# A change to a kernel

A Trainium2 kernel in Tile. Each change is traced through the code before it is run; then its result is given, and at the end why.

## The inputs

From the reference program:

~~~python
D_MODEL = 1024
BATCH = 1
SEQ = 256
DEPTH = 1
MEM_LEN = 256
NSA_HEADS = 8
NSA_GROUPS = 2
NSA_HPG = NSA_HEADS // NSA_GROUPS
NSA_DH = D_MODEL // 16
NSA_WIDTH = NSA_HEADS * NSA_DH
KV_WIDTH = NSA_GROUPS * NSA_DH
CMP_LEN = 32
CMP_STRIDE = 16
SEL_BLOCK = 64
SEL_TOP = 16
WINDOW = 512
NSA_QBLOCK = 64
CONV_WIDTH = D_MODEL // 2
CONV_K = 31
GLA_HEADS = 4
GLA_DK = D_MODEL // 16
GLA_DV = D_MODEL // 8
GLA_RANK = 16
GLA_TAU = 16.0
GLA_CHUNK = 64
REL_BUCKETS = 32
REL_MAX_DIST = 128
XA_HEADS = 4
XA_DH = D_MODEL // XA_HEADS
N_EXPERTS = 32
TOP_K = 4
D_EXPERT = D_MODEL
SWIGLU_ALPHA = 1.702
SWIGLU_LIMIT = 7.0
MOE_BLOCK = 128
N_BRANCH = 3
BRANCH_WIDTH = D_MODEL // 2
DEEPNORM_ALPHA = (2 * DEPTH) ** 0.25
DEEPNORM_BETA = (8 * DEPTH) ** -0.25
IN_SIZES = (NSA_WIDTH, 6 * KV_WIDTH, 3 * NSA_HEADS, 2 * CONV_WIDTH,
            GLA_HEADS * GLA_DK, GLA_HEADS * GLA_DK, GLA_HEADS * GLA_DV, GLA_RANK,
            GLA_HEADS * GLA_DV, N_BRANCH * D_MODEL)
~~~

The reference program's inputs, by name, type and shape:

~~~text
x: float32 [1, 256, 1024]
mem: float32 [1, 256, 1024]
rel_bias: float32 [32, 8]
w_in: float32 [1, 1024, 6952]
cmp_pe: float32 [1, 2, 32, 64]
cmp_w1: float32 [1, 2, 32, 64, 64]
cmp_b1: float32 [1, 2, 64]
cmp_w2: float32 [1, 2, 64, 64]
conv_w: float32 [1, 31, 512]
conv_b: float32 [1, 512]
conv_norm_g: float32 [1, 512]
conv_norm_b: float32 [1, 512]
gla_gate_w: float32 [1, 16, 256]
gla_gate_b: float32 [1, 256]
gla_norm_g: float32 [1, 128]
w_branch: float32 [1, 3, 512, 1024]
w_out: float32 [1, 1024, 1024]
xa_wq: float32 [1, 1024, 1024]
xa_wkv: float32 [1, 1024, 2048]
xa_wo: float32 [1, 1024, 1024]
router_w: float32 [1, 1024, 32]
router_b: float32 [1, 32]
expert_w_gu: float32 [1, 32, 1024, 2048]
expert_b_gu: float32 [1, 32, 2048]
expert_w_down: float32 [1, 32, 1024, 1024]
expert_b_down: float32 [1, 32, 1024]
norm_g: float32 [1, 3, 1024]
norm_b: float32 [1, 3, 1024]
~~~

## The kernel

This version passes the check below. Parts that the changes do not touch are left out, as marked.

~~~python
import math
from contextlib import ExitStack
import numpy as np
import concourse.bass as bass
import concourse.tile as tile
from concourse import mybir
import concourse._compat as _compat
def _warn_once_fixed(msg, *args, **kwargs):
    kwargs.pop("level", None)
_compat.warn_once_per_call_stack = _warn_once_fixed
_compat.log.warn_once_per_call_stack = _warn_once_fixed
try:
    bass.log.warn_once_per_call_stack = _warn_once_fixed
except Exception:
    pass
F32 = mybir.dt.float32
F32R = mybir.dt.float32r
I32 = mybir.dt.int32
U32 = mybir.dt.uint32
AF = mybir.ActivationFunctionType
ALU = mybir.AluOpType
AX = mybir.AxisListType
ENG = mybir.EngineType
PSUM = bass.MemoryType.PSUM
DRAM = bass.MemoryType.DRAM
P = 128
S = 256
D = 1024
E = 32
CAP = 64
ALPHA = 2.0 ** 0.25
NEG = -1.0e30
TAPS = 31
NCMP = 15
R0 = 6
RM = 12
class Front:
    def __init__(self, tc, I, dbg):
        self.tc, self.nc, self.I, self.dbg = tc, tc.nc, I, dbg
    def dump(self, name, ap):
        if self.dbg and name in self.dbg:
            self.nc.sync.dma_start(self.dbg[name], ap)
    def copy(self, out, in_, scale=1.0):
        self.nc.scalar.activation(out, in_, AF.Copy, scale=scale)
    def split(self, h, l, src):
        self.copy(h, src)
        self.nc.vector.tensor_sub(l, src, h.bitcast(F32))
    def transpose(self, out, in_):
        k = in_.shape[0]
        self.nc.tensor.transpose(out, in_, self.ident[0:k, 0:k])
    def bank(self):
        return self.ps_s.tile([P, 512], F32, name="s")
    def wslot(self, w, r0, c0, n, pair=False):
        t = self.ring.tile([P, 4, 512], F32, name="w")
        self.nc.sync.dma_start(t[:, :, :n], w[r0:r0 + 512, c0:c0 + n].rearrange("(j p) c -> p j c", p=P))
        h = self.wsp.tile([P, 4, 512], F32R, name="wh")
        l = self.wsp.tile([P, 4, 512], F32R, name="wl")
        if pair:
            for j in range(4):
                hv, lv = (a[:, j, :].rearrange("p (i g d) -> p i g d", i=4, g=2) for a in (h, l))
                self.split(hv, lv, t[:, j, :].rearrange("p (g i d) -> p i g d", g=2, i=4))
        else:
            self.split(h[:, :, :n], l[:, :, :n], t[:, :, :n])
        return h, l
    def project(self, w, c0, n, outs, x, nslots=2, pair=False):
        nc = self.nc
        xh, xl = x
        nb = 1 + max(o[0] for o in outs)
        banks = []
        for b in range(nb):
            bk = self.ps_b.tile([P, 512], F32, name="big")
            banks.append(bk)
        seen = set()
        for s in range(nslots):
            wh, wl = self.wslot(w, s * 512, c0, n, pair)
            for j in range(4):
                kt = s * 4 + j
                last = kt == nslots * 4 - 1
                for o in outs:
                    b, off = o[0], o[1]
                    if o[2] == 'T':
                        ops = ((o[3](wh, j), xh[:, kt, :]), (o[3](wh, j), xl[:, kt, :]), (o[3](wl, j), xh[:, kt, :]))
                        dst = banks[b][:, off:off + S]
                    else:
                        t = o[4]
                        ts = slice(t * P, t * P + P)
                        a, z = o[3]
                        ops = ((xh[:, kt, ts], wh[:, j, a:z]), (xh[:, kt, ts], wl[:, j, a:z]), (xl[:, kt, ts], wh[:, j, a:z]))
                        dst = banks[b][:, off:off + z - a]
                    for i, (l, r) in enumerate(ops):
                        nc.tensor.matmul(dst, l, r, start=(b not in seen), stop=(last and i == 2), skip_group_check=True)
                        seen.add(b)
        return banks
    @staticmethod
    def col(a):
        return lambda w, j: w[:, j, a:a + P]
    def projT(self, w, c0, x, nslots=2, pair=False):
        return self.project(w, c0, 512, [(m // 2, (m % 2) * S, 'T', self.col(m * P)) for m in range(4)], x, nslots, pair)
    def projN(self, w, c0, x, nslots=2):
        return self.project(w, c0, 512, [(t, 0, 'N', (0, 512), t) for t in range(2)], x, nslots)
    def to_T(self, pool, nat, nk, name, nbufs=None):
        h = pool.tile([P, nk, S], F32R, name=name + "h", bufs=nbufs)
        l = pool.tile([P, nk, S], F32R, name=name + "l", bufs=nbufs)
        for k2 in range(nk // 2):
            b = self.bank()
            for k in range(2):
                for t in range(2):
                    self.transpose(b[:, k * S + t * P:k * S + t * P + P],
                                   nat[:, t, (k2 * 2 + k) * P:(k2 * 2 + k) * P + P])
            v = b[:].rearrange("p (k t) -> p k t", k=2)
            self.split(h[:, 2 * k2:2 * k2 + 2, :], l[:, 2 * k2:2 * k2 + 2, :], v)
        return h, l
    def bcast_rows(self, dst, src):
        n = src.shape[-1]
        self.nc.scalar.dma_start(dst, bass.AP(tensor=src.tensor, offset=src.offset, ap=[[0, P], [1, n]]))
    def consts(self, cst):
        nc, I = self.nc, self.I
        self.ident = cst.tile([P, P], F32, name="ident")
        self.ones = cst.tile([P, P], F32, name="ones")
        nc.vector.memset(self.ones[:], 1.0)
        nc.gpsimd.affine_select(out=self.ident[:], in_=self.ones[:], pattern=[[-1, P]], compare_op=ALU.is_equal,
                                fill=0.0, base=0, channel_multiplier=1)
        self.nhalf = cst.tile([P, 8], F32, name="nhalf")
        nc.vector.memset(self.nhalf[:], -0.5)
    def rpow(self, pool, out, in_, eps, n):
        v = pool.tile([P, 8], F32, name="rp")
        self.nc.vector.tensor_scalar_add(v[:, :n], in_, eps)
        self.nc.gpsimd.tensor_tensor(out=out, in0=v[:, :n], in1=self.nhalf[:, :n], op=ALU.pow)
    def norm(self, pool, r, out, gb):
        nc = self.nc
        st = pool.tile([P, 2, 6], F32, name="st")
        for c in range(2):
            nc.vector.bn_stats(st[:, c, :], r[:, c * 512:c * 512 + 512])
        mv = pool.tile([P, 2], F32, name="mv")
        nc.vector.bn_aggr(mv[:], st[:])
        rs = pool.tile([P, 1], F32, name="rs")
        self.rpow(pool, rs[:], mv[:, 1:2], 1e-5, 1)
        nc.vector.tensor_scalar(out, r, mv[:, 0:1], rs[:, 0:1], op0=ALU.subtract, op1=ALU.mult)
        nc.vector.tensor_mul(out, out, gb[:, 0, :])
        nc.vector.tensor_add(out, out, gb[:, 1, :])
    def rel_table(self, pool):
        nc, I = self.nc, self.I
        rel = pool.tile([33, 8], F32, name="rel")
        nc.vector.memset(rel[:], NEG)
        nc.scalar.dma_start(rel[0:32, :], I['rel_bias'])
        oh = pool.tile([33, 512], F32, name="oh")
        nc.scalar.dma_start(oh[:], I['onehot'])
        q = pool.tile([P, 8, 512], F32, name="relq")
        for h in range(8):
            b = self.bank()
            nc.tensor.matmul(b[:], rel[:, h:h + 1].to_broadcast([33, P]), oh[:], start=True, stop=True)
            if h % 2:
                nc.vector.tensor_copy(q[:, h, :], b[:])
            else:
                self.copy(q[:, h, :], b[:])
        skew = self.dram.tile([P, 8, 512], F32, name="skew")
        nc.scalar.dma_start(skew[:], q[:])
        return skew
    def rel_wide(self, wide, skew):
        d = skew[:]
        self.nc.scalar.dma_start(wide[:], bass.AP(tensor=d.tensor, offset=d.offset + 127,
                                                  ap=[[8 * 512 - 1, P], [512, 8], [1, 384]]))
    def conv_in(self, pool):
        nc, I = self.nc, self.I
        w = I['w_in']
        rows = pool.tile([34, 512], F32, name="crow")
# ... lines 167 to 170 left out
        self.cp = cp = pool.tile([P, 4, 34], F32, name="cp")
# ... lines 172 to 175 left out
        u = pool.tile([P, 4, 30 + S], F32, name="cu")
        nc.vector.memset(u[:, :, 0:30], 0.0)
        sg = pool.tile([P, 4, S], F32, name="csg")
# ... lines 179 to 186 left out
    def conv_out(self, pool, opool):
        nc = self.nc
        u, cp = self.cu, self.cp
        y = pool.tile([P, 4, S], F32, name="cy")
# ... lines 191 to 195 left out
        omean = pool.tile([P, P], F32, name="omean")
# ... lines 197 to 201 left out
        sq = pool.tile([P, 4, S], F32, name="csg")
# ... lines 203 to 207 left out
        rs = pool.tile([P, 2], F32, name="crs")
# ... lines 209 to 215 left out
        sg = pool.tile([P, 4, S], F32, name="csg")
        nc.scalar.activation(sg[:], y[:], AF.Sigmoid)
        nc.vector.tensor_mul(y[:], y[:], sg[:])
        h = opool.tile([P, 4, S], F32R, name="boh")
        l = opool.tile([P, 4, S], F32R, name="bol")
        self.split(h[:], l[:], y[:])
        self.dump('conv', y[:])
        return h, l
    def gla_in(self, keep, pool):
        nc, I = self.nc, self.I
        w = I['w_in']
        self.gq = pool.tile([P, 2, S], F32, name="gq")
        self.gk = pool.tile([P, 2, S], F32, name="gk")
# ... lines 229 to 231 left out
        self.gv = pool.tile([P, 2, 512], F32, name="gv")
# ... lines 233 to 235 left out
        gg = pool.tile([P, P], F32, name="gg")
        self.bcast_rows(gg[:], I['gla_norm_g'])
        self.sgr = pool.tile([P, 2, 512], F32, name="sgr")
# ... lines 239 to 244 left out
    def misc_in(self, keep, pool):
        nc, I = self.nc, self.I
        w = I['w_in']
        mw = pool.tile([P, 8, 40], F32, name="mw")
        nc.scalar.dma_start(mw[:, :, 0:16], w[:, 3352:3368].rearrange("(j p) c -> p j c", p=P))
        nc.scalar.dma_start(mw[:, :, 16:40], w[:, 1280:1304].rearrange("(j p) c -> p j c", p=P))
        mh = pool.tile([P, 8, 40], F32R, name="mh")
        ml = pool.tile([P, 8, 40], F32R, name="ml")
# ... lines 253 to 262 left out
        ga = pool.tile([P, 2, 16], F32, name="ga")
        nc.vector.tensor_copy(ga[:], v[:, :, 0:16])
        self.ng = keep.tile([P, 2, 8, 3], F32, name="ng")
# ... lines 266 to 269 left out
        gaT = pool.tile([16, S], F32, name="gaT")
        nc.vector.tensor_copy(gaT[:], b[0:16, 0:S])
        gw = pool.tile([16, S], F32, name="gw")
# ... lines 273 to 276 left out
        z = pool.tile([P, 2, S], F32, name="gz")
        for m in range(2):
            nc.vector.tensor_scalar_add(z[:, m, :], b[:, m * S:m * S + S], self.rowc[:, m:m + 1])
        az = pool.tile([P, 2, S], F32, name="ge")
# ... lines 281 to 284 left out
        self.gB = pool.tile([P, 2, 2, P], F32, name="gB")
# ... lines 286 to 289 left out
    def gla(self, pool, opool):
        nc, I = self.nc, self.I
        lm = pool.tile([P, 6, P], I32, name="lm")
        nc.scalar.dma_start(lm[:], I['levels'])
        at = pool.tile([P, 2, 4, P], F32, name="gat")
        ax = pool.tile([P, 2, 2, P], F32, name="gax")
        nc.vector.memset(at[:], 0.0)
        B = self.gB[:].rearrange("p m t s -> p (m t s)")
        q = self.gq[:].rearrange("p m t -> p (m t)")
        k = self.gk[:].rearrange("p m t -> p (m t)")
        for lev in range(-1, 8):
            if lev < 0:
                L = R = None
            else:
# ... lines 304 to 306 left out
                dd = pool.tile([P, 512], F32, name="gd", bufs=2)
                xx = pool.tile([P, 512], F32, name="gx", bufs=3)
# ... lines 309 to 353 left out
        oc = pool.tile([P, 2, 512], F32, name="goc")
        for t in range(2):
# ... lines 356 to 362 left out
            ss = pool.tile([P, 4], F32, name="gss")
            junk = pool.tile([P, P], F32, name="junk")
# ... lines 365 to 367 left out
            rs = pool.tile([P, 4], F32, name="grs")
# ... lines 369 to 373 left out
        self.dump('gla', oc[:])
        return self.to_T(opool, oc, 4, "bo")
    def nsa_in(self, pool):
        nc, I = self.nc, self.I
        w = I['w_in']
        self.nq = pool.tile([P, 4, S], F32, name="nq")
# ... lines 380 to 382 left out
        pe = pool.tile([16, 2, P], F32, name="pe")
        for kv in range(2):
            nc.scalar.dma_start(pe[:, kv, :], I['cmp_pe'][kv].rearrange("(a b) d -> a (b d)", b=2))
        b = self.bank()
        for kv in range(2):
            self.transpose(b[:, kv * 16:kv * 16 + 16], pe[:, kv, :])
        peT = pool.tile([P, 2, 16], F32, name="peT")
        nc.vector.tensor_copy(peT[:], b[:, 0:32].rearrange("p (a l) -> p a l", a=2))
        b = self.project(w, 512, 512, [(0, 0, 'T', self.col(0)), (0, S, 'T', self.col(P)), (1, 0, 'T', self.col(2 * P)),
                                       (1, S, 'N', (384, 512), 0), (1, S + P, 'N', (384, 512), 1)], self.x)
        self.nk = pool.tile([P, 2, S], F32, name="nk")
        self.nv = pool.tile([P, 2, 2, P], F32, name="nv")
        blk = pool.tile([P, 2, 16, 2, NCMP], F32, name="blk")
        for kv in range(2):
            for g in range(2):
                for lp in range(2):
                    src = b[0][g * 64:g * 64 + 64, kv * S + lp:kv * S + lp + 1]
                    src = bass.AP(tensor=src.tensor, offset=src.offset, ap=[src.ap[0], [2, 16], [16, NCMP]])
                    rr = slice(lp * 64, lp * 64 + 64)
                    nc.vector.tensor_add(blk[rr, kv, :, g, :], src, peT[rr, kv, :, None].to_broadcast([64, 16, NCMP]))
        self.copy(self.nk[:, 0, :], b[1][:, 0:S])
        self.copy(self.nv[:, 0], b[1][:, S:].rearrange("p (t c) -> p t c", t=2))
# ... lines 405 to 407 left out
        w1 = self.ring.tile([P, 2, 16, 64], F32, name="w")
        for kv in range(2):
            nc.sync.dma_start(w1[:, kv], I['cmp_w1'][kv].rearrange("(a b) d e -> (b d) a e", b=2))
        w2 = pool.tile([P, 64], F32, name="cw2")
        nc.scalar.dma_start(w2[:], I['cmp_w2'].rearrange("k d e -> (k d) e"))
        b = self.bank()
        for kv in range(2):
            for a in range(16):
                nc.tensor.matmul(b[kv * 64:kv * 64 + 64, 0:30], w1[:, kv, a, :], blk[:, kv, a].rearrange("p g c -> p (g c)"),
                                 start=(a == 0), stop=(a == 15), skip_group_check=True)
        y = pool.tile([P, 30], F32, name="cmy")
        nc.vector.tensor_scalar_add(y[:], b[:, 0:30], self.rowc[:, 2:3])
        t2 = pool.tile([P, 30], F32, name="cmt")
# ... lines 421 to 433 left out
        self.kc = pool.tile([P, NCMP], F32, name="kc")
        nc.vector.tensor_copy(self.kc[:], b[:, 0:NCMP])
        self.vc = pool.tile([NCMP, P], F32, name="vc")
        nc.vector.tensor_copy(self.vc[:], b2[0:NCMP, 0:P])
    def nsa(self, pool, opool, wide):
        nc = self.nc
        oa = pool.tile([P, 2, 512], F32, name="noa")
        for t in range(2):
            ts = slice(t * P, t * P + P)
            for br in range(3):
                acc = self.bank()
                sums = pool.tile([P, 8], F32, name="nsum")
                for g in range(2):
# ... lines 447 to 451 left out
                    s = pool.tile([P, 4, 16] if br == 0 else [P, 4, S], F32, name="nsc" if br == 0 else "ns", bufs=3)
# ... lines 453 to 462 left out
                    mx = pool.tile([P, 4], F32, name="nmx")
# ... lines 464 to 470 left out
                    for j in range(1 if br == 0 else t + 1):
# ... lines 472 to 475 left out
                        pt = pool.tile([P, 4, P], F32, name="npt", bufs=3)
# ... lines 477 to 486 left out
                cf = pool.tile([P, 8], F32, name="ncf")
# ... lines 488 to 496 left out
                else:
                    tmp = pool.tile([P, 8, 64], F32, name="ntmp")
                    nc.vector.tensor_mul(tmp[:], av, cb)
                    nc.vector.tensor_add(ov, ov, tmp[:])
        self.dump('nsa', oa[:])
        return self.to_T(opool, oa, 4, "bo")
    def merge(self, pool, merged, br, o, first, last, mh, ml):
        nc, I = self.nc, self.I
        for half in range(2):
            g = pool.tile([P, 4, S], F32, name="mg")
# ... lines 507 to 510 left out
            for i in range(2):
# ... lines 512 to 516 left out
                else:
                    nc.vector.tensor_mul(gi, gi, v)
                    nc.vector.tensor_add(merged[:, ms, :], merged[:, ms, :], gi)
                if last:
                    self.split(mh[:, ms, :], ml[:, ms, :], merged[:, ms, :])
    def out_norm(self, pool, w, o, res, out, gb):
# ... lines 523 to 525 left out
        for c in range(4):
            bk = self.ps_b.tile([P, 512], F32, name="big")
# ... lines 528 to 543 left out
    def mem_kv(self, pool, kT, v):
        nc, I = self.nc, self.I
        mem = self.ring.tile([P, 2, D], F32, name="w")
# ... lines 547 to 556 left out
    def xattn(self, pool, x1, kT, v):
        nc, I = self.nc, self.I
        x1T = self.to_T(pool, x1, 8, "xo")
        q = pool.tile([P, 8, S], F32, name="xq")
# ... lines 561 to 564 left out
        pt = pool.tile([P, 4, 2, S], F32, name="xpt")
        for t in range(2):
            ts = slice(t * P, t * P + P)
            p = pool.tile([P, 4, S], F32, name="xp", bufs=2)
            mx = pool.tile([P, 4], F32, name="xmx", bufs=2)
            sm = pool.tile([P, 4], F32, name="xsm", bufs=2)
# ... lines 571 to 584 left out
            for h in range(4):
                nc.vector.tensor_scalar_mul(p[:, h, :], p[:, h, :], sm[:, h:h + 1])
            for mt in range(2):
                b = self.bank()
                for h in range(4):
                    self.transpose(b[:, h * P:h * P + P], p[:, h, mt * P:mt * P + P])
                src = b[:].rearrange("p (h q) -> p h q", h=4)
                if mt:
                    self.copy(pt[:, :, mt, ts], src)
                else:
                    nc.vector.tensor_copy(pt[:, :, mt, ts], src)
        oh = pool.tile([P, 8, S], F32R, name="xoh")
        ol = pool.tile([P, 8, S], F32R, name="xol")
        for h in range(4):
            b = self.bank()
            for dt in range(2):
                for mt in range(2):
                    nc.tensor.matmul(b[:, dt * S:dt * S + S], v[:, mt, h * S + dt * P:h * S + dt * P + P], pt[:, h, mt, :],
                                     start=(mt == 0), stop=(mt == 1))
            self.split(oh[:, 2 * h:2 * h + 2, :], ol[:, 2 * h:2 * h + 2, :], b[:].rearrange("p (k t) -> p k t", k=2))
        return oh, ol
class Moe:
    def __init__(self, f, ring_of):
        self.f, self.nc, self.tc, self.I = f, f.nc, f.tc, f.I
        self.ring_of = ring_of
    def route(self, cst, wk, x2):
        nc, I, f = self.nc, self.I, self.f
        rw = wk.tile([P, 8, E], F32, name="rw", bufs=1)
        nc.scalar.dma_start(rw[:], I['router_w'].rearrange("(j p) e -> p j e", p=P))
        rb = wk.tile([P, E], F32, name="rb", bufs=1)
        f.bcast_rows(rb[:], I['router_b'])
        ioe = cst.tile([P, E], F32, name="ioe")
        nc.gpsimd.iota(ioe[:], pattern=[[1, E]], base=0, channel_multiplier=0, allow_small_or_imprecise_dtypes=True)
        tri = wk.tile([P, P], F32, name="tri", bufs=1)
        nc.gpsimd.affine_select(out=tri[:], in_=f.ones[:], pattern=[[1, P]], compare_op=ALU.is_gt, fill=0.0, base=0,
                                channel_multiplier=-1)
        xT = wk.tile([P, 8, S], F32, name="x2T", bufs=1)
        for k2 in range(4):
            b = f.bank()
            for k in range(2):
                for t in range(2):
                    f.transpose(b[:, k * S + t * P:k * S + t * P + P], x2[:, t, (k2 * 2 + k) * P:(k2 * 2 + k) * P + P])
            src = b[:].rearrange("p (k t) -> p k t", k=2)
            if k2 % 2:
                nc.vector.tensor_copy(xT[:, 2 * k2:2 * k2 + 2, :], src)
            else:
                f.copy(xT[:, 2 * k2:2 * k2 + 2, :], src)
        self.G = G = cst.tile([P, 2, E], F32, name="G")
        M = wk.tile([P, 2, E], F32, name="M", bufs=1)
        for t in range(2):
            b = f.bank()
            for kt in range(8):
                nc.tensor.matmul(b[:, 0:E], xT[:, kt, t * P:t * P + P], rw[:, kt, :], start=(kt == 0), stop=(kt == 7))
            lg = wk.tile([P, E], F32, name="lg")
            nc.vector.tensor_add(lg[:], b[:, 0:E], rb[:])
            m8 = wk.tile([P, 8], F32, name="m8")
            nc.vector.max(m8[:], lg[:])
            i8 = wk.tile([P, 8], U32, name="i8")
            nc.vector.max_index(i8[:], m8[:], lg[:])
            fi = wk.tile([P, 4], F32, name="fi")
            nc.vector.tensor_copy(fi[:], i8[:, 0:4])
            nm = wk.tile([P, 1], F32, name="nm")
            nc.vector.tensor_scalar_mul(nm[:], m8[:, 0:1], -1.0)
            ex = wk.tile([P, 4], F32, name="ex")
            sm = wk.tile([P, 1], F32, name="sm")
            nc.scalar.activation(ex[:], m8[:, 0:4], AF.Exp, bias=nm[:, 0:1], accum_out=sm[:])
            nc.vector.reciprocal(sm[:], sm[:])
            nc.vector.tensor_scalar_mul(ex[:], ex[:], sm[:, 0:1])
            for k in range(4):
                if k == 0:
                    nc.vector.tensor_scalar(G[:, t, :], ioe[:], fi[:, 0:1], ex[:, 0:1], op0=ALU.is_equal, op1=ALU.mult)
                    nc.vector.tensor_scalar(M[:, t, :], ioe[:], fi[:, 0:1], None, op0=ALU.is_equal)
                else:
                    tg = wk.tile([P, E], F32, name="tg")
                    nc.vector.tensor_scalar(tg[:], ioe[:], fi[:, k:k + 1], ex[:, k:k + 1], op0=ALU.is_equal, op1=ALU.mult)
                    nc.vector.tensor_add(G[:, t, :], G[:, t, :], tg[:])
                    nc.vector.scalar_tensor_tensor(M[:, t, :], ioe[:], fi[:, k:k + 1], M[:, t, :], op0=ALU.is_equal, op1=ALU.add)
        self.posm = posm = cst.tile([P, 2, E], F32, name="posm")
        b = f.bank()
        nc.tensor.matmul(b[:, 0:E], tri[:], M[:, 0, :], start=True, stop=True)
        nc.tensor.matmul(b[:, E:2 * E], tri[:], M[:, 1, :], start=True, stop=False)
        nc.tensor.matmul(b[:, E:2 * E], f.ones[:], M[:, 0, :], start=False, stop=True)
        nc.tensor.matmul(b[0:1, 2 * E:3 * E], f.ones[:, 0:1], M[:, 0, :], start=True, stop=False)
        nc.tensor.matmul(b[0:1, 2 * E:3 * E], f.ones[:, 0:1], M[:, 1, :], start=False, stop=True)
        nc.vector.tensor_scalar_add(posm[:], b[:, 0:2 * E].rearrange("p (t e) -> p t e", t=2), 1.0)
        nc.vector.tensor_mul(posm[:], posm[:], M[:])
        nc.vector.tensor_scalar_add(posm[:], posm[:], -1.0)
        self.cnt = cst.tile([1, E], I32, name="cnt")
        nc.vector.tensor_copy(self.cnt[:], b[0:1, 2 * E:3 * E])
    def load(self, e):
        W = []
        for k in range(8):
            w = self.ring_of()
            self.nc.sync.dma_start(w[:].rearrange("p a b -> p (a b)"), self.I['expert_w_gu'][e, k * P:k * P + P, :])
            W.append(w[:].rearrange("p a b -> p (a b)"))
        for k in range(4):
            w = self.ring_of()
            self.nc.sync.dma_start(w[:].rearrange("p a b -> p (a b)").rearrange("p (j d) -> p j d", j=2),
                                   self.I['expert_w_down'][e, k * 2 * P:(k + 1) * 2 * P, :].rearrange("(j p) d -> p j d", p=P))
            W.append(w[:].rearrange("p a b -> p (a b)"))
        return W
    def setup(self, cst, wk, pm, y, x2h, x2l):
        nc, I, f = self.nc, self.I, self.f
        self.y, self.wk, self.pm, self.x2h, self.x2l = y, wk, pm, x2h, x2l
        self.io = cst.tile([P, CAP], F32, name="io")
        nc.gpsimd.iota(self.io[:], pattern=[[1, CAP]], base=0, channel_multiplier=0, allow_small_or_imprecise_dtypes=True)
        self.bg = cst.tile([P, 2 * D], F32, name="bg")
        nc.gpsimd.memset(self.bg[:], 0.0)
        nc.scalar.dma_start(self.bg[0:E, :], I['expert_b_gu'])
        bd = wk.tile([P, D], F32, name="bd", bufs=1)
        nc.gpsimd.memset(bd[:], 0.0)
        nc.scalar.dma_start(bd[0:E, :], I['expert_b_down'])
        GT = wk.tile([P, 2, P], F32, name="GT", bufs=1)
        nc.gpsimd.memset(GT[:], 0.0)
        b = pm.tile([P, 512], F32, name="m")
        for t in range(2):
            f.transpose(b[0:E, t * P:t * P + P], self.G[:, t, :])
        nc.vector.tensor_copy(GT[0:E], b[0:E, 0:S].rearrange("p (t q) -> p t q", t=2))
        for t in range(2):
            for c in range(2):
                nc.tensor.matmul(y[:, t, c, :], GT[:, t, :], bd[:, c * 512:c * 512 + 512], start=True, stop=False,
                                 skip_group_check=True)
    def block(self, e, blk, W, last):
        nc, f, wk, pm, y = self.nc, self.f, self.wk, self.pm, self.y
        pe = wk.tile([P, 2, CAP], F32R, name="pe")
        for t in range(2):
            nc.vector.tensor_scalar(pe[:, t, :], self.io[:], float(CAP * blk), self.posm[:, t, e:e + 1], op0=ALU.add,
                                    op1=ALU.is_equal)
        pf = pe[:].bitcast(F32)
        pg = wk.tile([P, 2, 2, CAP], F32, name="pg")
        for t in range(2):
            nc.vector.tensor_scalar_mul(pg[:, t], pf[:, t, None, :].to_broadcast([P, 2, CAP]), self.G[:, t, e:e + 1])
        b = pm.tile([P, 512], F32, name="m")
        for t in range(2):
            f.transpose(b[:, t * P:t * P + P], pg[:, t].rearrange("p a s -> p (a s)"))
        pgT = wk.tile([P, 2, P], F32, name="pgT")
        f.copy(pgT[:], b[:, 0:S].rearrange("p (t q) -> p t q", t=2))
        b = pm.tile([P, 512], F32, name="m")
        for d in range(8):
            ds_ = slice(d * P, d * P + P)
            for i, (x, t) in enumerate(((self.x2h, 0), (self.x2l, 0), (self.x2h, 1), (self.x2l, 1))):
                nc.tensor.matmul(b[:, d * CAP:d * CAP + CAP], x[:, t, ds_], pe[:, t, :], start=(i == 0), stop=(i == 3))
        xT = wk.tile([P, 8, CAP], F32, name="xT")
        nc.vector.tensor_copy(xT[:], b[:].rearrange("p (d s) -> p d s", d=8))
        gu = self.pgu.tile([P, 2, 512], F32, name="gu")
        for k in range(9):
            for c in range(4):
                h, j = c % 2, c // 2
                cs = slice(c * 512, c * 512 + 512)
                if k == 0:
                    l, r = f.ident[:, e:e + 1].to_broadcast([P, CAP]), self.bg[:, cs]
                else:
                    l, r = xT[:, k - 1, :], W[k - 1][:, cs]
                nc.tensor.matmul(gu[64 * h:64 * h + 64, j, :], l, r, start=(k == 0), stop=(k == 8), skip_group_check=True)
        gc = wk.tile([P, 512], F32, name="gc")
        nc.vector.tensor_scalar_min(gc[:], gu[:, 0, :], 7.0)
        sg = wk.tile([P, 512], F32, name="sg")
        nc.scalar.activation(sg[:], gc[:], AF.Sigmoid, scale=1.702)
        uc = wk.tile([P, 512], F32, name="uc")
        nc.vector.tensor_scalar(uc[:], gu[:, 1, :], 7.0, -7.0, op0=ALU.min, op1=ALU.max)
        nc.vector.tensor_mul(gc[:], gc[:], sg[:])
        nc.vector.scalar_tensor_tensor(uc[:], uc[:], 1.0, gc[:], op0=ALU.add, op1=ALU.mult)
        b = pm.tile([P, 512], F32, name="m")
        for j in range(4):
            f.transpose(b[:, j * P:j * P + P], uc[:, j * P:j * P + P])
        hT = wk.tile([P, 4, 2, CAP], F32, name="hT")
        nc.vector.tensor_copy(hT[:], b[:].rearrange("p (j h s) -> p j h s", j=4, h=2))
        pd = self.pgu.tile([P, 512], F32, name="pd")
        for k in range(8):
            h, j = k // 4, k % 4
            for c in range(2):
                nc.tensor.matmul(pd[64 * c:64 * c + 64, :], hT[:, j, h, :],
                                 W[8 + k // 2][:, (k % 2) * D + c * 512:(k % 2) * D + c * 512 + 512],
                                 start=(k == 0), stop=(k == 7), skip_group_check=True)
        ye = wk.tile([P, 512], F32, name="ye")
        f.copy(ye[:], pd[:])
        for t in range(2):
            for c in range(2):
                nc.tensor.matmul(y[:, t, c, :], pgT[64 * c:64 * c + 64, t, :], ye[64 * c:64 * c + 64, :], start=False,
                                 stop=last, skip_group_check=True)
    def run(self, ne=E):
        nc, tc = self.nc, self.tc
        for e in range(ne):
            W = self.load(e)
            self.block(e, 0, W, e == ne - 1)
            n = nc.values_load(self.cnt[0:1, e:e + 1], engines=[ENG.PE, ENG.Activation, ENG.DVE], min_val=0, max_val=S)
            with tc.If(n > CAP):
                self.block(e, 1, W, e == ne - 1)
                with tc.If(n > 2 * CAP):
                    self.block(e, 2, W, e == ne - 1)
                    self.block(e, 3, W, e == ne - 1)
def hybrid_layer(tc, I, out, dbg=None, stop=None, ne=E):
    nc = tc.nc
    f = Front(tc, I, dbg)
    left, right = "left", "right"
    with ExitStack() as top:
        cst = top.enter_context(tc.tile_pool(name="cst", bufs=1))
        f.ring = top.enter_context(tc.tile_pool(name="ring", bufs=R0, side="right"))
        f.dram = top.enter_context(tc.tile_pool(name="dram", bufs=1, space=DRAM))
        f.consts(cst)
        front = ExitStack()
        f.ps_b = front.enter_context(tc.tile_pool(name="ps_b", bufs=4, space=PSUM))
        f.ps_s = front.enter_context(tc.tile_pool(name="ps_s", bufs=4, space=PSUM))
        f.wsp = front.enter_context(tc.tile_pool(name="wsp", bufs=2))
        mix = ExitStack()
        keep = mix.enter_context(tc.tile_pool(name="keep", bufs=1))
        xn = f.ring.tile([P, 2, D], F32, name="w")
        xv = I['x'].rearrange("(t p) d -> p t d", p=P)
        for t in range(2):
            nc.sync.dma_start(xn[:, t, :], xv[:, t, :])
        f.x = f.to_T(keep, xn, 8, "x")
        rows3 = keep.tile([3, P], F32, name="rows3")
        nc.scalar.dma_start(rows3[0:2, :], I['gla_gate_b'].rearrange("a (m p) -> (a m) p", p=P))
        nc.scalar.dma_start(rows3[2:3, :], I['cmp_b1'].rearrange("k d -> (k d)")[None, :])
        f.rowc = keep.tile([P, 3], F32, name="rowc")
        b = f.bank()
        f.transpose(b[:, 0:3], rows3[:])
        nc.vector.tensor_copy(f.rowc[:], b[:, 0:3])
        with tc.tile_pool(name="relp", bufs=1) as relp:
            skew = f.rel_table(relp)
        outs = mix.enter_context(tc.tile_pool(name="outs", bufs=2))
        conv = ExitStack()
        glap = conv.enter_context(tc.tile_pool(name="glap", bufs=1))
        convp = conv.enter_context(tc.tile_pool(name="convp", bufs=1))
        f.conv_in(convp)
        f.misc_in(keep, glap)
        f.gla_in(keep, glap)
        ob = f.conv_out(convp, outs)
        oc = f.gla(glap, outs)
        conv.close()
        nsap = ExitStack()
        np_ = nsap.enter_context(tc.tile_pool(name="nsap", bufs=1, reuse_waits="tile"))
        wide = np_.tile([P, 8, 384], F32, name="wide")
        f.rel_wide(wide, skew)
        f.nsa_in(np_)
        mgp = nsap.enter_context(tc.tile_pool(name="mgp", bufs=2, reuse_waits="tile"))
        merged = keep.tile([P, 8, S], F32, name="merged")
        f.merge(mgp, merged, 1, ob, True, False, None, None)
        oa = f.nsa(np_, outs, wide)
        f.merge(mgp, merged, 2, oc, False, False, None, None)
        mh = keep.tile([P, 8, S], F32R, name="xh")
        ml = keep.tile([P, 8, S], F32R, name="xl")
        f.merge(mgp, merged, 0, oa, False, True, mh, ml)
        nsap.close()
        x2pool = top.enter_context(tc.tile_pool(name="x2p", bufs=1, side="right", reuse_waits="tile"))
        x2h = x2pool.tile([P, 2, D], F32R, name="x2h")
        x2l = x2pool.tile([P, 2, D], F32R, name="x2l")
        x1p = ExitStack()
        x1 = x1p.enter_context(tc.tile_pool(name="x1p", bufs=1, side="right", reuse_waits="tile")).tile([P, 2, D], F32, name="x1")
        with tc.tile_pool(name="resp", bufs=1, reuse_waits="tile") as rp:
            gb = rp.tile([P, 2, D], F32, name="gb")
            f.bcast_rows(gb[:, 0, :], I['norm_g'][0:1, :])
            f.bcast_rows(gb[:, 1, :], I['norm_b'][0:1, :])
            res = rp.tile([P, 2, D], F32, name="res")
            nc.scalar.dma_start(res[:], xv)
            f.out_norm(rp, I['w_out'], (mh, ml), res, x1, gb)
        f.dump('x1', x1[:])
        mix.close()
        xa = ExitStack()
        xap = xa.enter_context(tc.tile_pool(name="xap", bufs=1, reuse_waits="tile"))
        kT = xap.tile([P, 8, S], F32, name="kT")
        v = xap.tile([P, 2, D], F32, name="v")
        f.mem_kv(xap, kT, v)
        o = f.xattn(xap, x1, kT, v)
        gb = xap.tile([P, 2, D], F32, name="xgb")
        f.bcast_rows(gb[:, 0, :], I['norm_g'][1:2, :])
        f.bcast_rows(gb[:, 1, :], I['norm_b'][1:2, :])
        x2 = xap.tile([P, 2, D], F32, name="x2")
        f.out_norm(xap, I['xa_wo'], o, x1, x2, gb)
        f.dump('x2', x2[:])
        for t in range(2):
            f.split(x2h[:, t, :], x2l[:, t, :], x2[:, t, :])
        seq = [0]
        moe = Moe(f, None)
        with tc.tile_pool(name="rtp", bufs=2, reuse_waits="tile") as rtp:
            moe.route(cst, rtp, x2)
        xa.close()
        x1p.close()
        front.close()
        mo = ExitStack()
        mcst = mo.enter_context(tc.tile_pool(name="mcst", bufs=1, reuse_waits="tile"))
        wk = mo.enter_context(tc.tile_pool(name="wk", bufs=2, reuse_waits="tile"))
        moe.pgu = mo.enter_context(tc.tile_pool(name="pgu", bufs=1, space=PSUM))
        pm = mo.enter_context(tc.tile_pool(name="pm", bufs=1, space=PSUM))
        yp = mo.enter_context(tc.tile_pool(name="yp", bufs=1, space=PSUM))
        y = yp.tile([P, 2, 2, 512], F32, name="y")
        with tc.tile_pool(name="stp", bufs=1, reuse_waits="tile") as stp:
            moe.setup(mcst, stp, pm, y, x2h, x2l)
        moe.wk = wk
        rm = ExitStack()
        rmp = rm.enter_context(tc.tile_pool(name="rmp", bufs=RM, reuse_waits="tile"))
        def ring_of():
            i = seq[0] % (R0 + RM)
            seq[0] += 1
            if i < R0:
                w = f.ring.tile([P, 4, 512], F32, name="w")
            else:
                w = rmp.tile([P, 4, 512], F32, name="w2")
            return w
        moe.ring_of = ring_of
        moe.run(ne)
        rm.close()
        with tc.tile_pool(name="fin", bufs=2, reuse_waits="tile") as fp:
            gb = fp.tile([P, 2, D], F32, name="fgb", bufs=1)
            f.bcast_rows(gb[:, 0, :], I['norm_g'][2:3, :])
            f.bcast_rows(gb[:, 1, :], I['norm_b'][2:3, :])
            for t in range(2):
                r = fp.tile([P, D], F32, name="fr")
                o = fp.tile([P, D], F32, name="fo")
                for c in range(2):
                    cs = slice(c * 512, c * 512 + 512)
                    nc.vector.scalar_tensor_tensor(r[:, cs], x2h[:, t, cs].bitcast(F32), ALPHA, y[:, t, c, :],
                                                   op0=ALU.mult, op1=ALU.add)
                    nc.vector.scalar_tensor_tensor(r[:, cs], x2l[:, t, cs].bitcast(F32), ALPHA, r[:, cs],
                                                   op0=ALU.mult, op1=ALU.add)
                f.norm(fp, r[:], o[:], gb)
                nc.sync.dma_start(out[t * P:t * P + P, :], o[:])
        mo.close()
_INS = ['x', 'mem', 'rel_bias', 'w_in', 'cmp_pe', 'cmp_w1', 'cmp_b1', 'cmp_w2', 'conv_w', 'conv_b', 'conv_norm_g',
        'conv_norm_b', 'gla_gate_w', 'gla_gate_b', 'gla_norm_g', 'w_branch', 'w_out', 'xa_wq', 'xa_wkv', 'xa_wo',
        'router_w', 'router_b', 'expert_w_gu', 'expert_b_gu', 'expert_w_down', 'expert_b_down', 'norm_g', 'norm_b']
_ROWS = {'conv_b', 'conv_norm_g', 'conv_norm_b', 'gla_gate_b', 'gla_norm_g', 'router_b'}
def _constants():
    m = np.arange(512)
    dist = 255 - m
    n = np.maximum(dist, 0)
    ratio = np.log(np.maximum(n, 1).astype(np.float32) / np.float32(16)) / np.float32(math.log(8))
    large = 16 + (ratio * np.float32(16)).astype(np.int32)
    bucket = np.where(n < 16, n, np.minimum(large, 31))
    bucket = np.where(dist < 0, 32, bucket)
    onehot = (np.arange(33)[:, None] == bucket[None, :]).astype(np.float32)
    s, t = np.arange(P)[:, None], np.arange(P)[None, :]
    levels = [s == t]
    for lev in range(5):
        w = 1 << lev
        levels.append((s // (2 * w) == t // (2 * w)) & (s % (2 * w) < w) & (t % (2 * w) >= w))
    levels = np.ascontiguousarray(np.stack(levels, 1).astype(np.int32))
    return {'onehot': onehot, 'levels': levels}
def _arrays(inputs):
    arrays = {}
    for name in _INS:
        a = np.ascontiguousarray(inputs[name])
        if name != 'rel_bias':
            a = a[0]
        if name in _ROWS:
            a = a[None, :]
        arrays[name] = np.ascontiguousarray(a)
    arrays.update(_constants())
    return arrays
def kernel(**inputs):
    import concourse.bacc as _bacc
    import concourse.tile as _tile
    from concourse.bass_utils import run_bass_kernel_spmd as _run
    nc = _bacc.Bacc("TRN2", target_bir_lowering=False, num_devices=1)
    arrays, aps = {}, {}
    for name, a in _arrays(inputs).items():
        arrays[f"in_{name}_dram"] = a
        aps[name] = nc.dram_tensor(f"in_{name}_dram", a.shape, mybir.dt.from_np(a.dtype), kind="ExternalInput").ap()
    out = nc.dram_tensor("out_0_dram", (1, S, D), F32, kind="ExternalOutput").ap()
    with _tile.TileContext(nc) as tc:
        hybrid_layer(tc, aps, out[0])
    r = _run(nc, [arrays], core_ids=[0])
    return r.results[0]["out_0_dram"]
~~~

## The check

Each version is built for the chip and then run in the instruction-level simulator with its race detector on. The run must end, and the outputs must be finite and agree with the reference within bounds. A version can fail by a data race, a semaphore race, a deadlock, NaN or inf, wrong values, a read of memory that it has not written, or a refusal by the build. The simulator fills memory that was never written with NaN and refuses most reads of bytes that still belong to an earlier tile. Tile gives a tile its slot at its first write; tiles of one tag take their slots in the order in which the code first writes them, while other ready work may be reordered; a deadlock over slots is found when the kernel is built. The race detector takes semaphore waits and drains, with what follows from them, as order. Queue order serves between TensorE's matmuls and transposes, except in the row-tile case below; on another engine it does not order a compute instruction's write after an earlier compute instruction's read, whatever the distance. It also counts as data races, when nothing orders them, two engines on one PSUM bank and 32-partition quadrant, reads included; two matmuls from different row tiles of one tiling mode into one bank and quadrant; and two Pool instructions in which different Q7 cores both read or both write the same 16 partitions, the cores being counted from each operand's start partition. A wait on an engine's compute instruction covers its earlier compute instructions. Most reads of SBUF or PSUM bytes last written under another tensor's name are refused, padding included.

## Change 1, to the kernel above

~~~diff
--- before.py
+++ after.py
@@ -704,8 +704,8 @@
             for c in range(2):
                 nc.tensor.matmul(y[:, t, c, :], GT[:, t, :], bd[:, c * 512:c * 512 + 512], start=True, stop=False,
                                  skip_group_check=True)
-    def block(self, e, blk, W, last):
-        nc, f, wk, pm, y = self.nc, self.f, self.wk, self.pm, self.y
+    def maps(self, e, blk):
+        nc, wk = self.nc, self.wk
         pe = wk.tile([P, 2, CAP], F32R, name="pe")
         for t in range(2):
             nc.vector.tensor_scalar(pe[:, t, :], self.io[:], float(CAP * blk), self.posm[:, t, e:e + 1], op0=ALU.add,
@@ -714,6 +714,9 @@
         pg = wk.tile([P, 2, 2, CAP], F32, name="pg")
         for t in range(2):
             nc.vector.tensor_scalar_mul(pg[:, t], pf[:, t, None, :].to_broadcast([P, 2, CAP]), self.G[:, t, e:e + 1])
+        return pe, pg
+    def gather(self, pe, pg):
+        nc, f, wk, pm = self.nc, self.f, self.wk, self.pm
         b = pm.tile([P, 512], F32, name="m")
         for t in range(2):
             f.transpose(b[:, t * P:t * P + P], pg[:, t].rearrange("p a s -> p (a s)"))
@@ -724,8 +727,13 @@
             ds_ = slice(d * P, d * P + P)
             for i, (x, t) in enumerate(((self.x2h, 0), (self.x2l, 0), (self.x2h, 1), (self.x2l, 1))):
                 nc.tensor.matmul(b[:, d * CAP:d * CAP + CAP], x[:, t, ds_], pe[:, t, :], start=(i == 0), stop=(i == 3))
-        xT = wk.tile([P, 8, CAP], F32, name="xT")
-        nc.vector.tensor_copy(xT[:], b[:].rearrange("p (d s) -> p d s", d=8))
+        return pgT, b
+    def xT_of(self, b):
+        xT = self.wk.tile([P, 8, CAP], F32, name="xT")
+        self.nc.vector.tensor_copy(xT[:], b[:].rearrange("p (d s) -> p d s", d=8))
+        return xT
+    def up(self, e, W, xT):
+        nc, f = self.nc, self.f
         gu = self.pgu.tile([P, 2, 512], F32, name="gu")
         for k in range(9):
             for c in range(4):
@@ -736,6 +744,9 @@
                 else:
                     l, r = xT[:, k - 1, :], W[k - 1][:, cs]
                 nc.tensor.matmul(gu[64 * h:64 * h + 64, j, :], l, r, start=(k == 0), stop=(k == 8), skip_group_check=True)
+        return gu
+    def act(self, gu):
+        nc, f, wk, pm = self.nc, self.f, self.wk, self.pm
         gc = wk.tile([P, 512], F32, name="gc")
         nc.vector.tensor_scalar_min(gc[:], gu[:, 0, :], 7.0)
         sg = wk.tile([P, 512], F32, name="sg")
@@ -749,7 +760,10 @@
             f.transpose(b[:, j * P:j * P + P], uc[:, j * P:j * P + P])
         hT = wk.tile([P, 4, 2, CAP], F32, name="hT")
         nc.vector.tensor_copy(hT[:], b[:].rearrange("p (j h s) -> p j h s", j=4, h=2))
-        pd = self.pgu.tile([P, 512], F32, name="pd")
+        return hT
+    def down(self, e, W, hT, pgT, last):
+        nc, f, wk, pm, y = self.nc, self.f, self.wk, self.pm, self.y
+        pd = pm.tile([P, 512], F32, name="m")
         for k in range(8):
             h, j = k // 4, k % 4
             for c in range(2):
@@ -762,17 +776,33 @@
             for c in range(2):
                 nc.tensor.matmul(y[:, t, c, :], pgT[64 * c:64 * c + 64, t, :], ye[64 * c:64 * c + 64, :], start=False,
                                  stop=last, skip_group_check=True)
+    def block(self, e, blk, W, last):
+        pgT, b = self.gather(*self.maps(e, blk))
+        self.down(e, W, self.act(self.up(e, W, self.xT_of(b))), pgT, last)
     def run(self, ne=E):
         nc, tc = self.nc, self.tc
+        pgT, b = self.gather(*self.maps(0, 0))
+        xT = self.xT_of(b)
         for e in range(ne):
             W = self.load(e)
-            self.block(e, 0, W, e == ne - 1)
+            last = e == ne - 1
+            if not last:
+                m = self.maps(e + 1, 0)
+            gu = self.up(e, W, xT)
+            if not last:
+                pgT1, b = self.gather(*m)
+            hT = self.act(gu)
+            if not last:
+                xT = self.xT_of(b)
+            self.down(e, W, hT, pgT, last)
+            if not last:
+                pgT = pgT1
             n = nc.values_load(self.cnt[0:1, e:e + 1], engines=[ENG.PE, ENG.Activation, ENG.DVE], min_val=0, max_val=S)
             with tc.If(n > CAP):
-                self.block(e, 1, W, e == ne - 1)
+                self.block(e, 1, W, last)
                 with tc.If(n > 2 * CAP):
-                    self.block(e, 2, W, e == ne - 1)
-                    self.block(e, 3, W, e == ne - 1)
+                    self.block(e, 2, W, last)
+                    self.block(e, 3, W, last)
 def hybrid_layer(tc, I, out, dbg=None, stop=None, ne=E):
     nc = tc.nc
     f = Front(tc, I, dbg)
@@ -865,7 +895,7 @@
         mcst = mo.enter_context(tc.tile_pool(name="mcst", bufs=1, reuse_waits="tile"))
         wk = mo.enter_context(tc.tile_pool(name="wk", bufs=2, reuse_waits="tile"))
         moe.pgu = mo.enter_context(tc.tile_pool(name="pgu", bufs=1, space=PSUM))
-        pm = mo.enter_context(tc.tile_pool(name="pm", bufs=1, space=PSUM))
+        pm = mo.enter_context(tc.tile_pool(name="pm", bufs=2, space=PSUM))
         yp = mo.enter_context(tc.tile_pool(name="yp", bufs=1, space=PSUM))
         y = yp.tile([P, 2, 2, 512], F32, name="y")
         with tc.tile_pool(name="stp", bufs=1, reuse_waits="tile") as stp:
@@ -882,7 +912,8 @@
                 w = rmp.tile([P, 4, 512], F32, name="w2")
             return w
         moe.ring_of = ring_of
-        moe.run(ne)
+        with tc.manual_schedule():
+            moe.run(ne)
         rm.close()
         with tc.tile_pool(name="fin", bufs=2, reuse_waits="tile") as fp:
             gb = fp.tile([P, 2, D], F32, name="fgb", bufs=1)
~~~

### Trace

1. The diff, hunk by hunk.
- Hunk 1: the head of `block` becomes `maps(e, blk)`; tags "pe", "pg" in `wk` (bufs=2).
- Hunk 2: `maps` returns; `gather` starts; tag "m" in `pm`, tag "pgT" in `wk`.
- Hunk 3: `gather` returns `pgT` and the open PSUM tile `b`; the copy into "xT" moves to `xT_of`; `up` starts, tag "gu" in `pgu` (bufs=1).
- Hunk 4: `act(gu)`; tags "gc", "sg", "uc", "hT", one "m".
- Hunk 5: `pd` moves from `pgu` tag "pd" to `pm` tag "m".
- Hunk 6: new `block`; `run` is pipelined, with `pgT1` and `xT` of expert e+1 made before the `tc.If` of expert e.
- Hunk 7: `pm` goes to bufs=2.
- Hunk 8: `moe.run(ne)` sits inside `tc.manual_schedule()`.

2. PSUM space. The front pools close at `front.close()`. Before: gu [P,2,512] fp32 = 4096 bytes = 2 banks, pd 1, m 1, y [P,2,2,512] = 8192 bytes = 4; total 8. After: gu 4096 + m 2×2048 + y 8192 = 16384 bytes, exactly 8 banks. It fits. No SBUF tag is added and no SBUF `bufs` changes.

3. Tag "m" over the trips, two slots A and B. Does a live tile block a slot?
- `setup` writes one "m", read by `tensor_copy(GT[0:E], ...)`, then free.
- Prologue: m1 (transposes, read by `f.copy(pgT...)`), m2 (gather matmuls, read by `xT_of`). Both free after their reads.
- Trip e=0: `gather(*m)` gives m3 (read at once by the `pgT` copy) and m4 (held until `xT_of(b)`). `act` gives m5: m4 is live, m3 is released by the ScalarE copy, so m5 takes m3's slot. `xT_of(b)` reads m4. `down` gives m6 = `pd`, which needs m4 or m5 released; the `hT` copy and the `xT` copy are both written earlier in the code than `pd`'s matmuls.
- Trip e=15 repeats this. Trip e=31 has only m5 and m6.
At most two are live, and none crosses the `tc.If`: `pd` is read by `f.copy(ye[:], pd[:])` before it. Bufs=2 suffices.

4. Accumulation flags in the moved `pd`. `pd[64*c:64*c+64, :]` has `start=(k == 0)`: c=0 covers quadrants 0-1, c=1 quadrants 2-3. The Trainium skill, PSUM page, states that a first matmul clears bits for its bank only on the quadrants it writes, so the two groups are independent and stale bits left by transposes in that bank are cleared. All 128×512 elements are written under the new tile before `ye` reads them. In m4, group d finishes its four matmuls before group d+1 starts, so clearing bits loses nothing. The same page warns against two engines on one bank: m3 is read by ScalarE only, m4 and m5 by VectorE only, m6 by ScalarE only, each a tile of its own.

5. Row tiles. The `y` updates use `pgT[64*c:64*c+64, t, :]`, row tile 0 for c=0 and row tile 64 for c=1, into `y[:, t, c, :]`, bank 2t+c. Different row tiles go to different banks.

6. Data pairing. `up(e, W, xT)` gets the prologue's `xT` at e=0 and `xT_of(b)` from trip e−1, built from `maps(e, 0)`, later. `down(e, ..., pgT, ...)` runs before `pgT = pgT1`, so it uses expert e's map. At e=31 nothing new is made. The indices agree.

7. Tag "xT" in straight code. xT(e) is read by `up(e)`; xT(e+1) is written afterwards. On reaching the `tc.If` of trip e<31, xT(e+1) holds one slot and is next read by `up(e+1)` after the `If`. One slot is free.

8. Tag "pgT" in straight code. In trip e, pgT(e) is live until the `y` matmuls of `down(e)`, and pgT(e+1) is written in `gather`: two live, two slots. After `down(e)`, pgT(e) is released and pgT(e+1) crosses the `If`. One slot is free.

9. The conditional blocks. Question: is one free slot enough for three blocks? In the passing code no `wk` tile crossed the `If`; now two do.
- `block(e,1)`: `gather` writes pgT' into the free slot, `xT_of` writes xT' into the free slot, `up` reads xT', `down` reads pgT'. Both end inside the outer body, before the inner `If` in code order.
- `block(e,2)`: pgT'' needs the slot of pgT', whose last readers are block 1's `y` matmuls. xT'' needs xT', last read by block 1's `up`.
- `block(e,3)`: pgT''' waits for block 2's `y` matmuls. Those need `ye`, written by ScalarE in block 2. If ScalarE issued block 3's `pgT` copy ahead of block 2's `ye` copy, the two would wait on each other. In code order the `ye` copy and `sg` activation of block 2 precede block 3's `pgT` copy on ScalarE, so no cycle arises. On VectorE, block 3's `xT` copy follows block 2's `up`, which depends only on earlier work.
Every slot wait points to an instruction earlier in the code. The held tiles keep their slots until their readers after the `If`, and no instruction inside the `If` waits on them.

10. Skipped branch. When n ≤ 64 nothing inside runs; pgT(e+1) and xT(e+1) were written before the branch, unconditionally, so the reads after it find their own bytes. The next writes of these tags in trip e+1 go to the other slot: pgT(e+2) in `gather`, xT(e+2) after `up(e+1)`.

11. Tags "pe", "pg", "gu". `maps(e+1,0)` writes pe and pg, both consumed in `gather` of the same trip. `gu` has one slot; `act(gu)` reads it in the same trip, and `gather` between them touches no "gu". The next `up` waits on those VectorE reads.

12. Engine neighbours. VectorE order in a trip: pe, pg, then `gc`, `uc`, `hT` copy, `xT` copy. TensorE order: `up`, gather transposes and matmuls, act transposes, `down`. The act transposes wait on `uc`, which waits on `gu` and `sg`; ScalarE runs the `pgT` copy, then `sg`, and the `pgT` copy waits only on the gather transposes, already issued. No cycle. No explicit waits existed in the removed block; all are generated by Tile from tile accesses.

13. Weights. `load(e)` takes 12 of 18 ring slots; W(e) is read through block 3 of trip e. Loads of trip e+1 come after the `If` in code, and their slots are released by earlier reads. The diff does not alter this.

14. `tc.manual_schedule()`. Steps 3, 9 and 12 show that code order itself is free of slot cycles, which is the order the name suggests; nothing printed removes dependency tracking.

15. Weighing. No certain fault was found. The riskiest new accesses are pgT(e+1) and xT(e+1) held across `tc.If(n > CAP)` with a single spare slot; `wk = ... tile_pool(name="wk", bufs=2, ...)` supplies that slot, and each block's tiles end before the next block's begin. The held m4 is covered by `pm` at `bufs=2`. The residual risks are a slot deadlock at build around the nested `If` and a refusal tied to the manual schedule, both possible and neither shown by the printed lines. The forecast is a pass.

Verdict before the run: it passes the check (chance of passing: 62 in 100).

### Result

The version deadlocked.

~~~text
DeadlockException: Deadlock detected!
Tile pgT_4482 (needed by I-4472, BassTileConditionalBlock from kernel.py::801) is waiting for a slot of tag 'pgT' (without tag= or offset=, a tile's tag is its name) of pool 'wk' (bufs=2); only 1 of that tag's slots is held (by pgT_4385), but this control-flow block can't start until as many are free as its body uses.
Tile w_4849 (needed by I-4850, InstDMACopy from kernel.py::678) is waiting for a slot of tag 'w' (without tag= or offset=, a tile's tag is its name) of pool 'ring' (bufs=6); all of that tag's slots are held by w_4315, w_4317, w_4319, w_4321, w_4323, w_4325.
If the tiles on a line above must be live at the same time, raise bufs= for their tag or give some of them another tag.
  line 975, in kernel: with _tile.TileContext(nc) as tc:
~~~

## Trying a fix

The message says the block opened by `with tc.If(n > CAP):` needs more free `pgT` slots than the one left beside `pgT_4385`. Change 1's `gather(*m)` makes expert e+1's map before that `If`, and its `y` matmuls come after it. The body makes three `pgT` tiles, for blocks 1, 2 and 3; all its slots must be free before it starts, so step 9's reuse inside the body does not help. `xT = self.xT_of(b)` carries `xT` across in the same way. `w_4849` is a consequence: it waits for the first expert's ring weights, which the blocked body still reads. This repair keeps carried tiles out of the tags the body uses. Separate one-slot tags inside the body do so whatever the body's count, while a larger `bufs` might raise that count too.

~~~diff
--- before.py
+++ after.py
@@ -716,10 +716,10 @@
             nc.vector.tensor_scalar_mul(pg[:, t], pf[:, t, None, :].to_broadcast([P, 2, CAP]), self.G[:, t, e:e + 1])
         return pe, pg
-    def gather(self, pe, pg):
+    def gather(self, pe, pg, sfx=""):
         nc, f, wk, pm = self.nc, self.f, self.wk, self.pm
         b = pm.tile([P, 512], F32, name="m")
         for t in range(2):
             f.transpose(b[:, t * P:t * P + P], pg[:, t].rearrange("p a s -> p (a s)"))
-        pgT = wk.tile([P, 2, P], F32, name="pgT")
+        pgT = wk.tile([P, 2, P], F32, name="pgT" + sfx, bufs=1 if sfx else None)
         f.copy(pgT[:], b[:, 0:S].rearrange("p (t q) -> p t q", t=2))
         b = pm.tile([P, 512], F32, name="m")
@@ -729,6 +729,6 @@
                 nc.tensor.matmul(b[:, d * CAP:d * CAP + CAP], x[:, t, ds_], pe[:, t, :], start=(i == 0), stop=(i == 3))
         return pgT, b
-    def xT_of(self, b):
-        xT = self.wk.tile([P, 8, CAP], F32, name="xT")
+    def xT_of(self, b, sfx=""):
+        xT = self.wk.tile([P, 8, CAP], F32, name="xT" + sfx, bufs=1 if sfx else None)
         self.nc.vector.tensor_copy(xT[:], b[:].rearrange("p (d s) -> p d s", d=8))
         return xT
@@ -778,6 +778,6 @@
                                  stop=last, skip_group_check=True)
     def block(self, e, blk, W, last):
-        pgT, b = self.gather(*self.maps(e, blk))
-        self.down(e, W, self.act(self.up(e, W, self.xT_of(b))), pgT, last)
+        pgT, b = self.gather(*self.maps(e, blk), "c")
+        self.down(e, W, self.act(self.up(e, W, self.xT_of(b, "c"))), pgT, last)
     def run(self, ne=E):
         nc, tc = self.nc, self.tc
~~~

The body now uses `pgTc` and `xTc`, which nothing carries across the `If`; every other body tag is consumed before it. One slot each suffices, since each block's readers precede the next block's writes in code order, as with the single `gu` slot. The cost is 1024 + 2048 = 3072 bytes per partition, bringing the counted SBUF total to about 206,900 of about 212,800. Remaining risks are allocator overhead and a fault hidden behind the deadlock; a pass is more likely. Chance of passing: 85 in 100.

The patched version passed the check.

The run confirms that body tags which no carried tile shares remove the deadlock; it was not run on a chip. The `xT` half was not tested alone. "step 9's reuse inside the body does not help" is too broad: three `pgTc` tiles reuse one slot. The patch cures the fault for the check and keeps the pipelining, but gives up the second slot, so block 3's map must wait for block 2's `y` matmuls.

## Why change 1 failed

The deciding rule comes from the message: a control-flow block "can't start until as many are free as its body uses". The claim is made at entry, for the block as a unit, so with one of two slots free the body of the outer `If` does not start. The held tile is released only by `down` of the next trip, which sits behind the block: a cycle, found at build.

The number claimed is not the number of tiles. The patched body still writes three maps, through one slot of a tag of its own, and it builds. Reuse within a body therefore works; what fails is entering while a carried tile holds a slot that the body claims.

In the passing kernel `block` made and finished every `pgT` and `xT` itself, so none was held on entry and both slots of each tag were free.

On a chip. The build stops while the instructions are being ordered, so no program exists and nothing reaches a chip.

The trace in hindsight. Step 9 asked the right question, "is one free slot enough for three blocks?", and answered it as if a conditional body took slots one tile at a time, like straight code. The entry of the block as one unit was never tested. "Every slot wait points to an instruction earlier in the code" is false for that reason: the block's wait points to a reader that comes after the `If`. Its closing clause, "no instruction inside the `If` waits on them", is false too: every instruction of the body waits with the block for the carried map's slot.

Its remark that each block can reuse the slot of the one before is not the error: the patched version does so on one slot per tag. The error is that the straight code's held tile shares the tag. Steps 7 and 8 had already found one of two slots held across the `If`, a state that the passing kernel never had, and that was the place to ask what the block needs on entry.

Step 14 ("free of slot cycles") and step 15 ("supplies that slot") inherit the error. The PSUM total of 8 banks in step 2 holds.

To carry over. When pipelining leaves a tile live across a `tc.If` whose body makes tiles of the same tag, check that the slots left free cover what the whole body, nested blocks included, claims on entry. A spare slot that would serve straight code in turn may not be enough; a separate tag for the body's tiles removes the conflict.
